# A change to a kernel

A Trainium2 kernel in Tile. Each change is traced through the code before it is run; then its result is given, and at the end why.

## The inputs

From the reference program:

~~~python
D_MODEL = 1024
BATCH = 1
SEQ = 256
DEPTH = 1
HEAD_DIM = 64
DIL_GROUPS = ((128, 1), (512, 4), (2048, 16))
A_HEADS_PER_GROUP = 4
A_HEADS = A_HEADS_PER_GROUP * len(DIL_GROUPS)
A_OUT = A_HEADS_PER_GROUP * HEAD_DIM
B_HEADS = 4
B_V_DIM = 2 * HEAD_DIM
B_OUT = B_HEADS * B_V_DIM
C_HEADS = 4
C_OUT = C_HEADS * HEAD_DIM
IDX_HEADS = 8
IDX_DIM = 64
TOPK_MAX = 256
D_FF = 2816
NUM_BUCKETS = 32
MAX_DISTANCE = 2048
BIAS_HEADS = A_HEADS + B_HEADS + C_HEADS
Q_BLOCK = 128
RMS_EPS = 1e-6
A_QKV_COLS = 3 * A_HEADS * HEAD_DIM
B_QK_COLS = 4 * B_HEADS * HEAD_DIM
B_V_COLS = B_HEADS * B_V_DIM
C_COLS = C_HEADS * HEAD_DIM + 2 * HEAD_DIM
IDX_COLS = IDX_HEADS * IDX_DIM + IDX_DIM + IDX_HEADS
GATE_COLS = 3 * D_MODEL
N_IN = A_QKV_COLS + B_QK_COLS + B_V_COLS + C_COLS + IDX_COLS + GATE_COLS
DEPTH_2 = 2
MEM_LEN = 256
MLA_HEADS = 8
MLA_NOPE = 64
MLA_ROPE = 32
MLA_V = 64
MLA_Q_RANK = 384
MLA_KV_RANK = 256
ROPE_BASE = 10000.0
NSA_HEADS = 8
NSA_KV_HEADS = 2
NSA_DH = 64
def setup_inputs(seed=0):
    out = dict(first_inputs(seed))
    for name, value in second_inputs(seed + 1).items():
        if name != "x":
            out[name + "_2"] = value
    return out
def setup_inputs(seed=0):
    import zlib
    import numpy as np
    out = dict(_drawn_inputs(seed))
    spreads = {}
    factors = {'diff_lambda': 6.145,
     'ffn2_norm': 3.001,
     'ln_in_g_2': 2.715,
     'ln_mem_g_2': 8.0,
     'ln_mem_b_2': 5.563,
     'mla_cq_g_2': 8.0,
     'mla_ckv_g_2': 8.0,
     'nsa_pe_k_2': 8.0,
     'nsa_w1_k_2': 3.304,
     'nsa_b1_k_2': 8.0,
     'nsa_w2_k_2': 3.446,
     'nsa_pe_v_2': 8.0,
     'nsa_b1_v_2': 8.0,
     'ffn_conv_b_2': 6.474}
    for name, (base, spread) in spreads.items():
        noise = np.random.default_rng([zlib.crc32(name.encode()), seed]).standard_normal(out[name].shape)
        drawn = base * np.exp(spread * noise) if base else spread * noise
        out[name] = __import__('jax').numpy.asarray(drawn.astype(out[name].dtype))
    for name, factor in factors.items():
        out[name] = (out[name] * factor).astype(out[name].dtype)
    return out
~~~

## The kernel

This version passes the check below. Parts that the changes do not touch are left out, as marked.

~~~python
import math
from contextlib import ExitStack
import numpy as np
import concourse.bacc as bacc
import concourse.bass as bass
import concourse.tile as tile
from concourse import bass_utils, mybir
F32 = mybir.dt.float32
F32R = mybir.dt.float32r
BF16 = mybir.dt.bfloat16
AF = mybir.ActivationFunctionType
ALU = mybir.AluOpType
AX = mybir.AxisListType.X
S = 256
D = 1024
DFF = 2816
NEG = -float(2.0 ** 100)
SENT = -3.0e38
ALPHA = 4.0 ** 0.25
DIL = ((128, 1), (512, 4), (2048, 16))
P = 128
NRAW, NSPLIT, NPT, CV = 2, 4, 4, 512
def cols(*rs):
    return np.concatenate([np.arange(a, b) for a, b in rs])
def weight_plan():
    r = np.arange
    plan = {}
    for f in ("ffn1", "ffn2"):
        plan[f + "_gu"] = ((f + "_w_gate", f + "_w_up"), 0,
                           [cols((g * 256, g * 256 + 256), (DFF + g * 256, DFF + g * 256 + 256)) for g in range(11)], 4)
        plan[f + "_dn"] = (f + "_w_down", 0, [r(D)], 2)
    qa, ka, va = 0, 768, 1536
    b0 = 2304
    bv = b0 + 1024
    c0 = bv + 512
    ix = c0 + 384
    gt = ix + 584
    plan["in_idx"] = ("w_in", 0, [r(ix, ix + 512)], 4)
    plan["in_c"] = ("w_in", 0, [cols((c0, c0 + 320), (ix + 512, ix + 576), (c0 + 320, c0 + 384), (ix + 576, ix + 584))], 4)
    plan["in_aqk"] = ("w_in", 0, [r(qa + i * 512, qa + i * 512 + 512) for i in range(3)], 4)
    plan["in_v"] = ("w_in", 0, [r(va, va + 512), r(va + 512, va + 768), r(bv, bv + 512)], 4)
    plan["in_bqk"] = ("w_in", 0, [r(b0 + i * 512, b0 + i * 512 + 512) for i in range(2)], 4)
    plan["in_gate"] = ("w_in", 0, [r(gt + i * 512, gt + i * 512 + 512) for i in range(6)], 4)
    halves = [r(0, 512), r(512, 1024)]
    plan["br_ac"] = (("|", "w_branch_a", "w_branch_c"), 0, halves, 4)
    plan["br_b"] = ("w_branch_b", 0, halves, 4)
    plan["w_out"] = ("w_out", 0, halves, 4)
    nq = np.concatenate([cols((672 + h * 64, 672 + h * 64 + 64), (672 + (4 + h) * 64, 672 + (4 + h) * 64 + 64)) for h in range(4)])
    for l in range(2):
        L = str(l)
        plan["tok" + L] = ("w_in_2", l, [cols((0, 384), (1568, 1696)), cols((384, 672), (1824, 1976))], 4)
        plan["fea" + L] = ("w_in_2", l, [cols((1184, 1440)), nq[:256], nq[256:], cols((1440, 1568), (1696, 1824))], 8)
        plan["uq" + L] = ("mla_w_uq_2", l, [r(0, 384), r(384, 768)], 3)
        plan["ukv" + L] = ("mla_w_ukv_2", l, [r(0, 1024)], 2)
        plan["out" + L] = ("w_out_2", l, halves, 4)
        plan["xq" + L] = ("xa_wq_2", l, [r(i * 256, i * 256 + 256) for i in range(4)], 8)
        plan["xk" + L] = ("xa_wkv_2", l, [r(i * 256, i * 256 + 256) for i in range(4)], 8)
        plan["xv" + L] = ("xa_wkv_2", l, [r(1024, 1536), r(1536, 2048)], 4)
        plan["xo" + L] = ("xa_wo_2", l, halves, 4)
        plan["ux" + L] = ("ffn_w_up_2", l, [cols((0, 256), (DFF, DFF + 256))], 4)
        plan["up" + L] = ("ffn_w_up_2", l, [cols((j * P, j * P + P), (DFF + j * P, DFF + j * P + P)) for j in range(2, 22)], 8)
        plan["dn" + L] = ("ffn_w_down_2", l, [r(D)], 2)
    return plan
def pack_weight(inp, entry):
    src, layer, groups, kc = entry
    if isinstance(src, tuple):
        if src[0] == "|":
            w = np.concatenate([inp[s][layer] for s in src[1:]], axis=0)
        else:
            w = np.concatenate([inp[s][layer] for s in src], axis=1)
    else:
        w = inp[src][layer]
    nk = w.shape[0] // P
    flat, info = [], []
    off = 0
    for g in groups:
        wg = w[:, g].reshape(nk, P, len(g))
        for k in range(0, nk, kc):
            p = np.ascontiguousarray(wg[k:k + kc].transpose(1, 0, 2))
            n = p.shape[1] * p.shape[2]
            info.append((off, n, p.shape[2]))
            off += p.size
            flat.append(p.reshape(-1))
    return np.concatenate(flat), info
VEC = ["ffn1_norm", "mix_norm", "ffn2_norm", "ln_in_g_2", "ln_in_b_2", "ln_mem_g_2", "ln_mem_b_2"]
VEC_L = ["ln1_g_2", "ln1_b_2", "ln2_g_2", "ln2_b_2", "ln3_g_2", "ln3_b_2"]
def rel_bucket(dist):
    n = np.maximum(dist, 0)
    nf = np.maximum(n, 1).astype(np.float32)
    large = 16 + (np.log(nf / np.float32(16)) / np.float32(math.log(128)) * np.float32(16)).astype(np.int32)
    return np.where(n < 16, n, np.minimum(large, 31))
# ... lines 92 to 132 left out
def pack(inp):
# ... lines 134 to 148 left out
        parts = [inp["mla_cq_g_2"][l].reshape(3, P).T, inp["mla_ckv_g_2"][l].reshape(2, P).T,
                 inp["nsa_b1_k_2"][l].reshape(P, 1), inp["nsa_b1_v_2"][l].reshape(P, 1)]
# ... lines 151 to 157 left out
        lps.append(np.concatenate(parts, axis=1))
    arrays["lpar"] = np.stack(lps)
    w1 = []
    for l in range(2):
        for s in "kv":
            w = inp["nsa_w1_" + s + "_2"][l].reshape(2, 16, 64, P)
            w1.append(w.transpose(0, 2, 1, 3).reshape(P, 16 * P))
    arrays["w1"] = np.stack(w1)
    arrays.update({"c_" + k: v for k, v in shape_constants().items()})
    return {k: np.ascontiguousarray(v) for k, v in arrays.items()}, where
class Kern:
    def __init__(self, tc, ctx, a, where):
        self.tc, self.nc, self.a, self.where = tc, tc.nc, a, where
        nc = self.nc
        pool = lambda n, b=1, **k: ctx.enter_context(tc.tile_pool(name=n, bufs=b, **k))
        self.cst = pool("cst")
        self.wp = pool("wp")
        self.act = pool("act")
        self.tmp = pool("tmp", 2)
        self.sm = pool("sm", 8)
        self.ps = pool("ps", 2, space=bass.MemoryType.PSUM)
        self.X = [self.act.tile([P, D], F32, name=f"X{t}") for t in range(2)]
        self.xT = [self.act.tile([P, 8, S], F32R, name="xT" + x) for x in "hl"]
        for t in range(2):
            nc.sync.dma_start(self.X[t], a["x"][t])
        self.ident = self.const("ident", [P, P], F32)
        self.identb = self.const("identb", [P, P], BF16)
        self.mhalf = self.cst.tile([P, 16], F32, name="mhalf")
# ... lines 186 to 188 left out
    def const(self, name, shape, dt, pool=None):
        t = (pool or self.cst).tile(shape, dt, name="c_" + name)
        self.nc.sync.dma_start(t, self.a["c_" + name])
        return t
    def acc(self, shape=(P, 512)):
        return self.ps.tile(list(shape), F32, name="acc", tag="acc", bufs=4)
    def mm(self, shape=(P, 512)):
        return self.ps.tile(list(shape), F32, name="mm", tag="mm", bufs=2)
    def tp(self, shape=(P, 512)):
        return self.ps.tile(list(shape), F32, name="tp", tag="tp", bufs=2)
    def small(self, n, name="sm"):
        return self.sm.tile([P, n], F32, name=name, tag=f"sm{n}")
    def later(self, f):
        if f is not None:
            self.deferred.append(f)
    def flush(self):
        fs, self.deferred = self.deferred, []
        for f in fs:
            f()
    def fill(self, n=1):
        for _ in range(n):
            if self.jobs:
                self.jobs.pop(0)()
    def weave(self, gens, fills=(), skew=0):
        gens, fills = list(gens), list(fills)
        total, done, used = 3 * len(gens), 0, 0
        live = []
        def stage(g):
            nonlocal done, used
            ok = next(g, None) is not None
            done += 1
            while used < len(fills) and used * total < done * len(fills):
                fills[used]()
                used += 1
            return ok
# ... lines 224 to 231 left out
            used += 1
    def piece(self, name, i, pool=None):
        nc = self.nc
        off, n, width = self.where[name][i]
        src = self.a["w_" + name]
        raw = self.wp.tile([P, 2048], F32, name="wraw", tag="wraw", bufs=NRAW)
        hi, lo = [(pool or self.wp).tile([P, 2048], F32R, name="w" + x, tag="w" + x, bufs=2 if pool else NSPLIT)
                  for x in ("hi", "lo")]
        nc.sync.dma_start(raw[:, :n], bass.AP(tensor=src.tensor, offset=src.offset + off, ap=[[n, P], [1, n]]))
        for j in range(0, n, CV):
            e = min(n, j + CV)
            self.split(hi[:, j:e], lo[:, j:e], raw[:, j:e])
        v = lambda z: z[:, :n].rearrange("p (c n) -> p c n", n=width)
        return v(hi), v(lo)
    def product(self, out, pairs, first=True, last=True):
        n = len(pairs)
        for i, (x, y) in enumerate(((0, 0), (0, 1), (1, 0))):
            for j, (L, R) in enumerate(pairs):
                self.nc.tensor.matmul(out, L[x], R[y], start=first and i == j == 0, stop=last and i == 2 and j == n - 1)
    def split(self, hi, lo, src):
        self.nc.scalar.activation(hi, src, AF.Copy)
        self.nc.vector.tensor_tensor(lo, src, hi, op=ALU.subtract)
    def gain(self, i):
        g = self.act.tile([P, D], F32, name="gain", tag="gain", bufs=2)
        v = self.a["vec"]
        self.nc.sync.dma_start(g, bass.AP(tensor=v.tensor, offset=v.offset + i * D, ap=[[0, P], [1, D]]))
        return g
    def power(self, src, scale, eps):
        n = src.shape[-1]
        v = self.small(n, "pv")
        self.nc.vector.tensor_scalar(v, src, scale, eps, op0=ALU.mult, op1=ALU.add)
        r = self.small(n, "pr")
        self.nc.gpsimd.tensor_tensor(r, v, self.mhalf[:, :n], op=ALU.pow)
        return r
    def rms_x(self, t, g):
        nc = self.nc
        xn = self.tmp.tile([P, D], F32, name="xn", tag="xn")
        ss = self.small(1, "ss")
        nc.scalar.activation(xn, self.X[t], AF.Square, accum_out=ss)
        r = self.power(ss, 1.0 / D, 1e-6)
        for j in range(2):
            sl = slice(j * 512, j * 512 + 512)
            nc.vector.scalar_tensor_tensor(xn[:, sl], self.X[t][:, sl], r, g[:, sl], op0=ALU.mult, op1=ALU.mult)
        return xn
    def layer_norm(self, x, g, b):
        nc = self.nc
        st = self.sm.tile([P, 2, 6], F32, name="st", tag="st")
# ... lines 279 to 287 left out
        return x
    def transpose(self, src, n):
        p = self.tp((P, n, P))
        for c in range(n):
            self.nc.tensor.transpose(p[:, c], src[:, c * P:(c + 1) * P], self.ident)
        return p
    def to_xT(self, t, src, dst=None):
        hi, lo = self.half(dst or self.xT, t)
        for j in range(2):
            p = self.transpose(src[:, j * 512:j * 512 + 512], 4)
            self.split(hi[:, j * 4:j * 4 + 4], lo[:, j * 4:j * 4 + 4], p)
    def half(self, xT, t):
        return [z[:, :, t * P:t * P + P] for z in xT]
    def hand_over(self, srcs, fills=1, both=False):
        self.to_xT(0, srcs[0])
        self.fill(fills)
        if both:
            self.to_xT(1, srcs[1])
        else:
            self.later(lambda: self.to_xT(1, srcs[1]))
    def units(self, name, xT, evac, groups=None, kp=2, outer="g"):
        info = self.where[name]
        ws = {}
        def unit(g, t):
            for gg in ([g] if outer == "g" else range(len(info) // kp)):
                if gg not in ws:
                    ws[gg] = [self.piece(name, gg * kp + k) for k in range(kp)]
            w = ws[g]
            width = info[g * kp][2]
            kc = info[g * kp][1] // width
            ps = self.mm()
            for k in range(kp):
                self.product(ps[:, :width], [([z[:, k * kc + c, t * P:t * P + P] for z in xT], [z[:, c] for z in w[k]])
                                             for c in range(kc)], k == 0, k == kp - 1)
            self.flush()
            self.later(evac(g, t, ps[:, :width]))
        gs = range(len(info) // kp) if groups is None else groups
        order = [(g, t) for g in gs for t in range(2)] if outer == "g" else [(g, t) for t in range(2) for g in gs]
        return [lambda g=g, t=t: unit(g, t) for g, t in order]
    def unitsT(self, name, xT, evac, groups=None):
        def unit(g):
            w = self.piece(name, g)
            ps = self.mm((P, 2, S))
            for f in range(2):
                self.product(ps[:, f], [([z[:, k, f * P:f * P + P] for z in w], [z[:, k] for z in xT]) for k in range(8)])
            self.flush()
            self.later(evac(g, ps))
        return [lambda g=g: unit(g) for g in (range(len(self.where[name])) if groups is None else groups)]
    def run(self, us):
        for u in us:
            u()
    def down_units(self, name, hT, accs, wk):
        pieces = {}
        def run(t, i):
            if i not in pieces:
                pieces[i] = self.piece(name, i, wk)
            w = pieces[i]
            for n in range(2):
                self.product(accs[t][n], [(hT(t, i, c), [z[:, c, n * 512:n * 512 + 512] for z in w]) for c in range(2)],
                             i == 0, i == 10)
        return run
    def swiglu(self, f, wk, norm, extra={}):
        nc = self.nc
        accs = [[self.acc() for n in range(2)] for t in range(2)]
        H, W = {}, {}
        def up(t, i):
            if i not in W:
                W[i] = [self.piece(f + "_gu", i * 2 + k) for k in range(2)]
            w = W[i]
            ps = self.mm()
            for k in range(2):
                self.product(ps, [([z[:, 4 * k + c, t * P:t * P + P] for z in self.xT], [z[:, c] for z in w[k]])
                                  for c in range(4)], k == 0, k == 1)
            self.flush()
            th = wk.tile([P, 256], F32, name="th", tag="th")
            nc.scalar.activation(th, ps[:, :256], AF.Tanh, scale=0.5)
            h1 = wk.tile([P, 256], F32, name="h1", tag="h1")
            nc.vector.scalar_tensor_tensor(h1, th, 1.0, ps[:, :256], op0=ALU.add, op1=ALU.mult)
            h2 = wk.tile([P, 256], F32, name="h2", tag="h2")
            nc.vector.tensor_tensor(h2, h1, ps[:, 256:], op=ALU.mult)
            def turn():
                p = self.transpose(h2, 2)
                hh, hl = H[t, i] = [wk.tile([P, 2, P], F32R, name="h" + x, tag=f"h{x}{t}", bufs=3) for x in "hl"]
                self.split(hh, hl, p)
            self.later(turn)
        dn = self.down_units(f + "_dn", lambda t, i, c: [z[:, c] for z in H[t, i]], accs, wk)
        def resid(t):
            for n in range(2):
                sl = slice(n * 512, n * 512 + 512)
                nc.vector.scalar_tensor_tensor(self.X[t][:, sl], accs[t][n], 0.25, self.X[t][:, sl],
                                               op0=ALU.mult, op1=ALU.add)
            return norm(t)
        for i in range(11):
            up(0, i)
            up(1, i)
            if i in extra:
                extra[i]()
            if i:
                dn(0, i - 1)
                if i < 10:
                    dn(1, i - 1)
        self.flush()
        dn(0, 10)
        r0 = resid(0)
        dn(1, 9)
        dn(1, 10)
        return r0, resid(1)
    def softmax_rows(self, ps, n, p, sums):
        nc = self.nc
        nm = self.small(4, "nm")
        nc.vector.tensor_reduce(nm[:, :n], ps, axis=AX, op=ALU.max, negate=True)
        for h in range(n):
            nc.scalar.activation(p[:, h], ps[:, h], AF.Exp, bias=nm[:, h:h + 1], accum_out=sums[:, h:h + 1])
    def p_transposed(self, p, n, wk, on_act=False):
        nc = self.nc
        pt = wk.tile([P, 4, P], F32, name="pt", tag="pt", bufs=NPT)
        t = self.transpose(p, n)
        if on_act:
            nc.scalar.activation(pt[:, :n], t, AF.Copy)
        else:
            nc.vector.tensor_copy(pt[:, :n], t)
        return pt
    def qk_norm(self, ps, nh, wk):
        nc = self.nc
        q = wk.tile([P, 512], F32, name="qn", tag="w2k", bufs=4)
        w = q[:, :nh * 64].rearrange("p (h e) -> p h e", e=64)
        nc.scalar.activation(q[:, :nh * 64], ps, AF.Square)
        ss = self.small(8, "ss8")
        nc.vector.tensor_reduce(ss[:, :nh], w, axis=AX, op=ALU.add)
        r = self.power(ss[:, :nh], 1.0 / 64, 1e-6)
        nc.vector.tensor_tensor(w, ps.rearrange("p (h e) -> p h e", e=64), r[:, :, None].to_broadcast([P, nh, 64]),
                                op=ALU.mult)
        return q
    def bias_tables(self, wk):
        nc = self.nc
        rb = wk.tile([32, 20], F32, name="rb")
        nc.sync.dma_start(rb, self.a["rel_bias"])
        big = wk.tile([P, 8, 384], F32, name="big", tag="late")
        oh = big[:32, :4]
        nc.sync.dma_start(oh, self.a["c_onehot"])
        self.udram = self.tc.dram_tile([20, 384], F32, name="udram")
        for i, (lo, hi) in enumerate(((0, 4), (4, 8), (8, 12), (12, 20))):
            p = self.tp()
            nc.tensor.matmul(p[:hi - lo, :384], rb[:, lo:hi], oh[:, i], start=True, stop=True)
            u, n = big[:8, 4 + i % 2], big[:8, 6 + i % 2]
            nc.sync.dma_start(n[:hi - lo], self.a["c_uneg"][lo:hi])
            nc.vector.tensor_tensor(u[:hi - lo], p[:hi - lo, :384], n[:hi - lo], op=ALU.add)
            nc.sync.dma_start(self.udram[lo:hi], u[:hi - lo])
    def bias_load(self, wk, sets):
        nc = self.nc
        u = self.udram
        hi = wk.tile([P, 6, S], F32R, name="bhi", tag="bhi")
        lo = wk.tile([P, 6, S], F32R, name="blo", tag="blo")
        at = 0
        for first, step, n in sets:
            raw = self.tmp.tile([P, 4, S], F32, name="hraw", tag="xn")
# ... lines 444 to 448 left out
    def bias_mm(self, ps, b):
        nc = self.nc
        nc.tensor.matmul(ps, self.flip, b[0], start=True, stop=False)
        nc.tensor.matmul(ps, self.flip, b[1], start=False, stop=False)
    def mixer_setup(self, wk):
        nc, a = self.nc, self.a
        flip = self.const("flip", [P, P], F32, wk)
        self.flip = wk.tile([P, P], F32R, name="flipr")
        nc.vector.tensor_copy(self.flip, flip)
        self.causal = self.const("causal", [P, S], F32, wk)
        qkg = self.qkg = wk.tile([P, 7], F32, name="qkg")
# ... lines 460 to 462 left out
        dl = wk.tile([P, 512], F32, name="dl", tag="w2k", bufs=4)
# ... lines 464 to 468 left out
        de = wk.tile([P, 2], F32, name="de")
        nc.vector.tensor_reduce(de, dp, axis=AX, op=ALU.add)
        nc.scalar.activation(de, de, AF.Exp)
        nlam = self.nlam = wk.tile([P, 1], F32, name="nlam")
# ... lines 473 to 475 left out
    def mixer(self, wk, norm):
        nc, a = self.nc, self.a
        xT, qkg = self.xT, None
        cb = wk.tile([P, 8, S], F32, name="cb", tag="cb")
        widx = wk.tile([P, 2, 8], F32, name="widx")
        va = wk.tile([P, 2, 768], F32, name="va")
        vb = wk.tile([P, 2, 512], F32, name="vb")
        vc = wk.tile([P, 2, 64], F32, name="vc")
        oa = wk.tile([P, 2, 256], F32, name="oa")
        oc = wk.tile([P, 2, 256], F32, name="oc")
        th = wk.tile([P, 2, 2 * D], F32, name="th")
        selb = [wk.tile([P, S], BF16, name=f"selb{t}") for t in range(2)]
        def scaled(dst, src, c):
            nc.scalar.activation(dst, src, AF.Identity, scale=self.qkg[:, c:c + 1])
        def ev_idx(g_, t, ps):
            q = wk.tile([P, 512], F32, name="qi", tag="w2k", bufs=4)
            nc.scalar.activation(q, ps, AF.Copy)
            def turn():
                p = self.transpose(q, 4)
                nc.vector.tensor_copy(cb[:, 0:4, t * P:t * P + P], p)
            return turn
        def ev_c(g_, t, ps):
            q = self.qk_norm(ps[:, :320], 5, wk)
            dup = wk.tile([P, 4, 64], F32, name="dup", tag="dup")
# ... lines 500 to 503 left out
            def turn():
                p = self.tp((P, 4, P))
                for c in range(2):
                    nc.tensor.transpose(p[:, c], q[:, c * P:c * P + P], self.ident)
                    nc.tensor.transpose(p[:, 2 + c], dup[:, 2 * c:2 * c + 2], self.ident)
                sl = slice(t * P, t * P + P)
                scaled(cb[:, 5:7, sl], p[:, 0:2], 4)
                scaled(cb[:, 7, sl], p[:, 2], 5)
                nc.vector.tensor_copy(cb[:, 4, sl], p[:, 3])
            return turn
        def ev_aqk(g_, t, ps):
            q = self.qk_norm(ps, 8, wk)
            def turn():
                p = self.transpose(q, 4)
                sl = slice(t * P, t * P + P)
                nq = min(max(6 - 4 * g_, 0), 4)
                if nq:
                    scaled(qka[:, g_ * 4:g_ * 4 + nq, sl], p[:, :nq], 0)
                if nq < 4:
                    nc.vector.tensor_scalar(qka[:, g_ * 4 + nq:g_ * 4 + 4, sl], p[:, nq:], self.qkg[:, 1:2], None,
                                            op0=ALU.mult)
            return turn
        def ev_v(g_, t, ps):
            dst = (va[:, t, :512], va[:, t, 512:], vb[:, t])[g_]
            nc.scalar.activation(dst, ps, AF.Copy)
        def nk(t):
            return (256, 0) if t else (128, 128)
        def index(t):
            n, c0 = nk(t)
            nh = 512 // n
            w = wk.tile([P, S], F32, name="sc", tag="sc", bufs=2)[:, :n]
            for k0 in range(0, 4, nh):
# ... lines 536 to 541 left out
                for i in range(2):
                    r = wk.tile([P, 512], F32, name="rl", tag="w2k", bufs=4).rearrange("p (c k) -> p c k", k=n)
# ... lines 544 to 554 left out
        def attend_c(t, bias):
# ... lines 556 to 566 left out
            for i in range(2):
                p = wk.tile([P, 512], F32, name="pc", tag="w2k", bufs=4)
# ... lines 569 to 584 left out
        def attend_a(s0, t, bias):
# ... lines 586 to 599 left out
            for i in range(2):
                pr = self.tmp.tile([P, D], F32, name="pa", tag="xn")
# ... lines 602 to 622 left out
            for i in range(2):
# ... lines 624 to 629 left out
                nc.vector.tensor_scalar(oa[:, t, (s0 + i) * 64:(s0 + i) * 64 + 64], o, ris[i], None, op0=ALU.mult)
        idx = self.units("in_idx", xT, ev_idx)
        idx[0]()
        self.mixer_setup(wk)
        qka = wk.tile([P, 12, S], F32, name="qka", tag="late")
        idx[1]()
        self.run(self.units("in_c", xT, ev_c))
        fills = self.units("in_aqk", xT, ev_aqk) + self.units("in_v", xT, ev_v)
        self.run(fills[:2])
        self.weave([index(0), index(1)], fills[2:5])
        bias = [b[:, :4] for b in self.bias_load(wk, [(16, 1, 4)])]
        self.weave([attend_c(0, bias), attend_c(1, bias)], fills[5:])
        bt = wk.tile([P, 8, S], F32, name="bt", tag="cb")
        def ev_bqk(g_, t, ps):
            q = self.qk_norm(ps, 8, wk)
            def turn():
                p = self.transpose(q, 4)
                scaled(bt[:, g_ * 4:g_ * 4 + 4, t * P:t * P + P], p, 2 + g_)
            return turn
        late = {}
        def ev_gate(g_, t, ps):
            i, n = divmod(g_, 2)
            dst = late["y"][:, t, n * 512:n * 512 + 512] if i == 2 else th[:, t, i * D + n * 512:i * D + n * 512 + 512]
            nc.scalar.activation(dst, ps, AF.Tanh, scale=0.5)
        fills = self.units("in_bqk", xT, ev_bqk) + self.units("in_gate", xT, ev_gate)
        for i, s in enumerate((0, 2)):
            bias = self.bias_load(wk, [(s, 4, 3), (s + 1, 4, 3)])
# ... lines 657 to 659 left out
        l = wk.tile([P, 3 * D], F32, name="late", tag="late")
        ob = l[:, :D].rearrange("p (t c) -> p t c", t=2)
        y = late["y"] = l[:, D:].rearrange("p (t c) -> p t c", t=2)
        def attend_b(h0, t, bias):
# ... lines 664 to 675 left out
            for i in range(2):
                p = wk.tile([P, 512], F32, name="pb", tag="w2k", bufs=4)
# ... lines 678 to 684 left out
                nc.vector.scalar_tensor_tensor(pm[:, 0], pm[:, 1], ri[:, 1:2], pm[:, 0], op0=ALU.mult, op1=ALU.add)
                ws.append(p)
            yield 1
            pts = [self.p_transposed(w, n // P, wk) for w in ws]
            yield 1
            for i in range(2):
# ... lines 691 to 694 left out
                nc.vector.tensor_copy(ob[:, t, hs], o)
        wac = {}
        def turn_ac(t):
            hi, lo = self.half(xT, t)
            p = self.tp((P, 4, P))
            for c in range(2):
                nc.tensor.transpose(p[:, c], oa[:, t, c * P:c * P + P], self.ident)
                nc.tensor.transpose(p[:, 2 + c], oc[:, t, c * P:c * P + P], self.ident)
            self.split(hi[:, 0:4], lo[:, 0:4], p)
        def branch_ac(n, t):
            if n not in wac:
                wac[n] = self.piece("br_ac", n)
            yy = y[:, t, n * 512:n * 512 + 512]
            for i in (1, 0):
                ps = self.mm()
                self.product(ps, [([z[:, k, t * P:t * P + P] for z in xT], [z[:, k] for z in wac[n]])
                                  for k in (2 * i, 2 * i + 1)])
                if i == 1:
                    nc.vector.scalar_tensor_tensor(yy, yy, 1.0, ps, op0=ALU.add, op1=ALU.mult)
                else:
                    ta = th[:, t, n * 512:n * 512 + 512]
                    nc.vector.scalar_tensor_tensor(ta, ta, 1.0, ps, op0=ALU.add, op1=ALU.mult)
                    nc.gpsimd.tensor_tensor(yy, yy, ta, op=ALU.add)
        def turn_b(t):
            hi, lo = self.half(xT, t)
            sq = wk.tile([P, 512], F32, name="sq", tag="w2k", bufs=4)
            nc.scalar.activation(sq, ob[:, t], AF.Square)
# ... lines 722 to 726 left out
            def turn():
                p = self.transpose(ob[:, t], 4)
                g = self.qkg[:, 6:7]
                nc.scalar.activation(hi[:, 4:8], p, AF.Identity, scale=g)
                nc.vector.scalar_tensor_tensor(lo[:, 4:8], p, g, hi[:, 4:8], op0=ALU.mult, op1=ALU.subtract)
            return turn
        bias = self.bias_load(wk, [(12, 1, 4)])
        self.weave([attend_b(0, 0, bias), attend_b(2, 0, bias)], fills)
        wb = {}
        def branch_b(n, t):
            if n not in wb:
                wb[n] = self.piece("br_b", n)
            yy = y[:, t, n * 512:n * 512 + 512]
            ps = self.mm()
            self.product(ps, [([z[:, 4 + c, t * P:t * P + P] for z in xT], [z[:, c] for z in wb[n]]) for c in range(4)])
            self.flush()
            b = th[:, t, D + n * 512:D + n * 512 + 512]
            nc.vector.scalar_tensor_tensor(b, b, 1.0, ps, op0=ALU.add, op1=ALU.mult)
            nc.vector.tensor_tensor(yy, yy, b, op=ALU.add)
        for t in range(2):
            turn_ac(t)
        fills = [lambda n=n, t=t: branch_ac(n, t) for n in range(2) for t in range(2)]
        first = turn_b(0)
        fills.insert(1, first)
# ... lines 751 to 756 left out
        def ev(n, t, ps):
            xs = self.X[t][:, n * 512:n * 512 + 512]
            nc.vector.scalar_tensor_tensor(xs, ps, 0.5, xs, op0=ALU.mult, op1=ALU.add)
            if n == 1:
                res.append(norm(t))
        us = self.units("w_out", xT, ev)
        branch_b(0, 1)
        self.to_xT(0, y[:, 0])
# ... lines 765 to 769 left out
    def out_norm(self, name, add, norm):
        res = []
        def ev(n, t, ps):
            add(t, n, ps, self.X[t][:, n * 512:n * 512 + 512])
            if n == 1:
                res.append(norm(t))
        self.run(self.units(name, self.xT, ev))
        return res
    def layer_params(self, l, wk):
        nc = self.nc
        lp = wk.tile([P, 263], F32, name="lp")
        nc.sync.dma_start(lp, self.a["lpar"][l][:, :263])
        self.cqg, self.ckvg, self.b1 = lp[:, 0:3], lp[:, 3:5], lp[:, 5:7]
        self.pe = lp[:, 7:71].rearrange("p (s h i) -> p s h i", s=2, h=2)
        self.w2k, self.w2v = lp[:, 71:199], lp[:, 199:263]
    def memory_units(self, l, memT, wk):
        nc = self.nc
        kv = self.kv[l] = self.tc.dram_tile([P, 8, 512], F32, name=f"kv{l}")
        def keep(i, ps):
            s = wk.tile([P, 512], F32, name="kvs", tag="kvs", bufs=2)
            nc.scalar.activation(s, ps, AF.Copy)
            nc.sync.dma_start(kv[:, i], s)
        us = self.unitsT(f"xk{l}", memT, lambda g, ps: keep(g, ps.rearrange("p f s -> p (f s)")))
        return us + self.units(f"xv{l}", memT, lambda g, t, ps: keep(4 + 2 * t + g, ps))
    def nsa_mla(self, l, wk, fills):
        nc, a = self.nc, self.a
        xT = self.xT
        self.layer_params(l, wk)
        rope = self.rope
        vm, qT, kT = {}, {}, {}
        nqT = wk.tile([P, 4, S], F32, name="nqT")
        skT = [wk.tile([P, S], F32, name=f"skT{i}") for i in range(2)]
        sv = [wk.tile([P, 2, P], F32, name=f"sv{i}") for i in range(2)]
        cT = wk.tile([P, 2, 5, S], F32R, name="cT", tag="ct")
        cT = [cT[:, x] for x in range(2)]
        kr = wk.tile([P, 2, 32], F32, name="kr")
        gate = wk.tile([P, 2, 24], F32, name="gate")
        kc2 = wk.tile([P, 2, 2, 15, 16], F32, name="kc2", tag="kc")
        om = [self.tmp.tile([P, D], F32, name="om", tag="xn") for t in range(2)]
        def rotate(dst, src, t, nh):
            C = rope[:, t, None, 0:32].to_broadcast([P, nh, 32])
            m = wk.tile([P, 4, 32], F32, name="rot", tag="rot", bufs=2)[:, :nh]
            w = wk.tile([P, 4, 32], F32, name="rot2", tag="rot2", bufs=2)[:, :nh]
            nc.vector.tensor_tensor(w, src, C, op=ALU.mult)
            for i in range(2):
                sn = rope[:, t, None, 32 + i * 16:48 + i * 16].to_broadcast([P, nh, 16])
                nc.vector.tensor_tensor(m[:, :, i * 16:i * 16 + 16], src[:, :, 16 - i * 16:32 - i * 16], sn, op=ALU.mult)
            nc.vector.tensor_tensor(dst, w, m, op=ALU.add)
        def latent(t, ps, n, g, c0):
            q = wk.tile([P, 512], F32, name="lat", tag="w2k", bufs=4)
# ... lines 820 to 823 left out
            def turn():
                p = self.transpose(q, n)
                for c in range(n):
                    hi, lo = [z[:, c0 + c, t * P:t * P + P] for z in cT]
                    nc.scalar.activation(hi, p[:, c], AF.Identity, scale=g[:, c:c + 1])
                    nc.vector.scalar_tensor_tensor(lo, p[:, c], g[:, c:c + 1], hi, op0=ALU.mult, op1=ALU.subtract)
            return turn
        def ev_tok(g, t, ps):
            if g == 0:
                nc.scalar.activation(sv[0][:, t], ps[:, 384:512], AF.Copy)
                return latent(t, ps[:, :384], 3, self.cqg, 0)
            turn = latent(t, ps[:, :256], 2, self.ckvg, 3)
            nc.scalar.activation(sv[1][:, t], ps[:, 288:416], AF.Copy)
            nc.scalar.activation(gate[:, t], ps[:, 416:440], AF.Tanh, scale=0.5)
            rotate(kr[:, t:t + 1], ps[:, None, 256:288], t, 1)
            nc.vector.tensor_scalar(gate[:, t], gate[:, t], 0.5, 0.5, op0=ALU.mult, op1=ALU.add)
            return turn
        def ev_fea(g, ps):
            if g in (1, 2):
                nc.scalar.activation(nqT[:, 2 * (g - 1):2 * g], ps, AF.Copy, scale=0.125)
            elif g == 3:
                for i in range(2):
                    nc.scalar.activation(skT[i], ps[:, i], AF.Copy)
            else:
                for s in range(2):
                    for gg in range(2):
# ... lines 850 to 855 left out
        def ev_uq(g, t, ps):
            if t == 0:
                qT[g] = wk.tile([96, 4, S], F32, name="qT", tag="qT")
            q = wk.tile([P, 4, 96], F32, name="q96", tag="q96", bufs=3)
# ... lines 860 to 862 left out
            def turn():
                p = self.tp((96, 4, P))
                for h in range(4):
                    nc.tensor.transpose(p[:, h], q[:, h], self.ident)
                nc.scalar.activation(qT[g][:, :, t * P:t * P + P], p, AF.Copy, scale=96 ** -0.5)
            return turn
        wkv = []
        def ukv(g, t):
            if not wkv:
                wkv.append(self.piece(f"ukv{l}", 0))
            w = wkv[0]
            if t == 0:
                kT[g] = wk.tile([96, 4, S], F32, name="kT", tag="kT")
                vm[g] = wk.tile([P, 2, 4, 64], F32, name="vm", tag="vm")
            ps = self.mm()
            self.product(ps, [([z[:, 3 + c, t * P:t * P + P] for z in cT], [z[:, c, g * 512:g * 512 + 512] for z in w])
                              for c in range(2)])
            self.flush()
            k = wk.tile([P, 4, 96], F32, name="k96", tag="q96", bufs=3)
            v = ps.rearrange("p (h e) -> p h e", e=P)
            nc.scalar.activation(k[:, :, 0:64], v[:, :, 0:64], AF.Copy)
            nc.vector.tensor_copy(vm[g][:, t], v[:, :, 64:128])
            nc.gpsimd.tensor_copy(k[:, :, 64:96], kr[:, t:t + 1].to_broadcast([P, 4, 32]))
            def turn():
                p = self.tp((96, 4, P))
                for h in range(4):
                    nc.tensor.transpose(p[:, h], k[:, h], self.ident)
                nc.vector.tensor_copy(kT[g][:, :, t * P:t * P + P], p)
            self.later(turn)
        def pv(o, pt, nh, n, v):
            for h in range(nh):
                for k in range(n // P):
                    nc.tensor.matmul(o[:, h], pt[:, h * (n // P) + k], v(k, h), start=k == 0, stop=k == n // P - 1)
        def attend_mla(g, t, h0):
            n = 256 if t else 128
            nh = 512 // n
            ps = self.acc((P, nh, n))
# ... lines 900 to 902 left out
            p = wk.tile([P, 512], F32, name="pm", tag="w2k", bufs=4)
# ... lines 904 to 910 left out
            o = self.tp((P, nh, 64))
            pv(o, pt, nh, n, lambda k, h: vm[g][:, k, h0 + h])
            c0 = (4 * g + h0) * 64
            nc.vector.tensor_tensor(om[t][:, c0:c0 + nh * 64].rearrange("p (h e) -> p h e", e=64), o,
                                    ri[:, :nh, None].to_broadcast([P, nh, 64]), op=ALU.mult)
        def weigh(t, o, f, r0, nh, first):
            dst = om[t][:, 512:].rearrange("p (g r e) -> p g r e", g=2, e=64)[:, :, r0:r0 + nh]
            fb = f[:, :, :, None].to_broadcast([P, 2, nh, 64])
            if first:
                nc.vector.tensor_tensor(dst, o, fb, op=ALU.mult)
            else:
                m = wk.tile([P, 512], F32, name="wo", tag="w2k", bufs=4)
                m = m[:, :nh * P].rearrange("p (g r e) -> p g r e", g=2, e=64)
                nc.vector.tensor_tensor(m, o, fb, op=ALU.mult)
                nc.gpsimd.tensor_tensor(dst, dst, m, op=ALU.add)
        def gates(t, b, r0, nh):
            return gate[:, t].rearrange("p (g r b) -> p b g r", g=2, b=3)[:, b, :, r0:r0 + nh]
        def attend_nsa(t, r0, b):
            n, c0 = (256, 0) if t else (128, 128)
            nh = 512 // n
            pss = [self.acc((P, nh, n)) for i in range(2)]
# ... lines 932 to 942 left out
            for i in range(2):
                p = wk.tile([P, 512], F32, name="pm", tag="w2k", bufs=4)
                self.softmax_rows(pss[i], nh, p.rearrange("p (h k) -> p h k", k=n), sums[:, i * nh:i * nh + nh])
                prs.append(p)
            f3 = f[:, :2 * nh].rearrange("p (g r) -> p g r", g=2)
            nc.vector.reciprocal(f[:, :2 * nh], sums[:, :2 * nh])
# ... lines 949 to 953 left out
            for i in range(2):
                pv(o[:, i], pts[i], nh, n, lambda k, h: sv[b][:, k, i * 64:i * 64 + 64])
            weigh(t, o, f3, r0, nh, b == 0)
        cmp = {}
        def compress():
            hid = wk.tile([P, 2, 2, 16], F32, name="hid")
            tmp = wk.tile([P, 2, 2, 16], F32, name="hidt")
            raw = wk.tile([32, 2, P], F32, name="hraw")
            nc.vector.memset(hid, 0.0)
            for s in range(2):
                w1 = self.wp.tile([P, 2048], F32, name="w1", tag="wraw", bufs=NRAW)
# ... lines 965 to 983 left out
            kcmp = wk.tile([P, 2, 16], F32, name="kcmp")
            nc.vector.tensor_copy(kcmp, ps)
            rep = wk.tile([P, 2, 4, 16], F32, name="rep")
# ... lines 987 to 990 left out
            vbd = wk.tile([P, 8, 64], F32, name="vbd", tag="kc")
# ... lines 992 to 994 left out
        def attend_cmp(t):
# ... lines 996 to 1004 left out
            p = wk.tile([P, 8, 16], F32, name="pcm", tag="pcm", bufs=2)
# ... lines 1006 to 1040 left out
    def memory_attend(self, l, wk, fills):
        nc, xT = self.nc, self.xT
        kv = wk.tile([P, 8, 512], F32, name="kv")
# ... lines 1044 to 1046 left out
        qT = wk.tile([P, 8, S], F32, name="xqT")
        us = self.unitsT(f"xq{l}", xT, lambda g, ps: nc.scalar.activation(qT[:, 2 * g:2 * g + 2], ps, AF.Copy,
                                                                          scale=0.0625) and None)
        def attend(h0, t):
# ... lines 1051 to 1055 left out
            p = wk.tile([P, 2, S], F32, name="px", tag="w2k", bufs=4)
# ... lines 1057 to 1075 left out
    def conv_ffn(self, l, cw, wk, norm):
        nc, xT = self.nc, self.xT
        accs = [[self.acc() for n in range(2)] for t in range(2)]
        H = {}
        def ev(j, ps):
            us = [wk.tile([P, S], F32, name=n, tag=n) for n in ("ug", "ua")]
# ... lines 1082 to 1090 left out
            th = wk.tile([P, S], F32, name="th", tag="th")
# ... lines 1092 to 1094 left out
            hh, hl = H[j] = [wk.tile([P, S], F32R, name="h" + x, tag="h" + x, bufs=6) for x in "hl"]
# ... lines 1096 to 1098 left out
        def resid(t):
            for n in range(2):
                xs = self.X[t][:, n * 512:n * 512 + 512]
                nc.vector.scalar_tensor_tensor(xs, xs, ALPHA, accs[t][n], op0=ALU.mult, op1=ALU.add)
            return norm(t)
        turned = [self.tp((P, 2, S)) for j in range(2)]
        def ev_x(g_, t, ps):
            u = wk.tile([P, 512], F32, name="ux", tag="ux")
            nc.scalar.activation(u, ps, AF.Copy)
            def turn():
                for j in range(2):
                    for f in range(2):
                        c = (2 * f + j) * P
                        nc.tensor.transpose(turned[j][:, f, t * P:t * P + P], u[:, c:c + P], self.ident)
                    if t == 1:
                        ev(j, turned[j])
            return turn
# ... lines 1116 to 1129 left out
def deep(nc):
    return lambda t, n, ps, xs: nc.vector.scalar_tensor_tensor(xs, xs, ALPHA, ps, op0=ALU.mult, op1=ALU.add)
def program(tc, a, where, out, upto=99):
    nc = tc.nc
    with ExitStack() as ctx:
        K = Kern(tc, ctx, a, where)
        def rms(i):
            g = K.gain(i)
            return lambda t: K.rms_x(t, g)
        def ln(i):
            g, b = K.gain(i), K.gain(i + 1)
            return lambda t: K.layer_norm(K.X[t], g, b)
        def stop(n):
            if upto == n:
                K.flush()
                for t in range(2):
                    nc.sync.dma_start(out[t], K.X[t])
            return upto <= n
        g = K.gain(0)
        K.hand_over([K.rms_x(t, g) for t in range(2)])
        with tc.tile_pool(name="f1", bufs=2) as wk:
# ... lines 1151 to 1153 left out
        with tc.tile_pool(name="mx", bufs=1) as wk:
# ... lines 1155 to 1157 left out
        b2 = ctx.enter_context(tc.tile_pool(name="b2", bufs=1))
# ... lines 1159 to 1164 left out
        memT = [b2.tile([P, 8, S], F32R, name="mT" + x) for x in "hl"]
        with tc.tile_pool(name="f2", bufs=2) as wk:
            g, b = K.gain(5), K.gain(6)
            extra = {}
            for t in range(2):
                m = K.tmp.tile([P, D], F32, name="mem", tag="xn")
# ... lines 1171 to 1182 left out
        for l in range(2):
            with tc.tile_pool(name=f"nm{l}", bufs=1) as w:
# ... lines 1185 to 1193 left out
            with tc.tile_pool(name=f"xa{l}", bufs=1) as w:
# ... lines 1195 to 1198 left out
            with tc.tile_pool(name=f"ff{l}", bufs=2) as w:
                cw = w.tile([P, 4, 44], F32, name="cw", bufs=1)
# ... lines 1201 to 1206 left out
                    def last(t):
                        norm(t)
                        nc.sync.dma_start(out[t], K.X[t])
# ... lines 1210 to 1212 left out
def build(arrays, where, upto=99):
    nc = bacc.Bacc("TRN2", target_bir_lowering=False, num_devices=1)
    a = {k: nc.dram_tensor(k, v.shape, mybir.dt.from_np(v.dtype), kind="ExternalInput").ap() for k, v in arrays.items()}
    out = nc.dram_tensor("out", (2, P, D), F32, kind="ExternalOutput").ap()
    with tile.TileContext(nc) as tc:
        program(tc, a, where, out, upto)
    return nc
def kernel(**inputs):
    inp = {k: np.asarray(v) for k, v in inputs.items()}
    arrays, where = pack(inp)
    nc = build(arrays, where)
    res = bass_utils.run_bass_kernel_spmd(nc, [arrays], core_ids=[0])
    return res.results[0]["out"].reshape(1, S, D)
~~~

## The check

Each version is built for the chip and then run in the instruction-level simulator with its race detector on. The run must end, and the outputs must be finite and agree with the reference within bounds. A version can fail by a data race, a semaphore race, a deadlock, NaN or inf, wrong values, a read of memory that it has not written, or a refusal by the build. The simulator fills memory that was never written with NaN and refuses most reads of bytes that still belong to an earlier tile. Tile gives a tile its slot at its first write; tiles of one tag take their slots in the order in which the code first writes them, while other ready work may be reordered; a deadlock over slots is found when the kernel is built.

## Change 1, to the kernel above

~~~diff
--- before.py
+++ after.py
@@ -19,7 +19,7 @@
 ALPHA = 4.0 ** 0.25
 DIL = ((128, 1), (512, 4), (2048, 16))
 P = 128
-NRAW, NSPLIT, NPT, CV = 2, 4, 4, 512
+NRAW, NSPLIT, NPT, CV = 2, 8, 4, 1024
 def cols(*rs):
     return np.concatenate([np.arange(a, b) for a, b in rs])
 def weight_plan():
@@ -235,14 +235,21 @@
         off, n, width = self.where[name][i]
         src = self.a["w_" + name]
         raw = self.wp.tile([P, 2048], F32, name="wraw", tag="wraw", bufs=NRAW)
-        hi, lo = [(pool or self.wp).tile([P, 2048], F32R, name="w" + x, tag="w" + x, bufs=2 if pool else NSPLIT)
+        nc.sync.dma_start(raw[:, :n], bass.AP(tensor=src.tensor, offset=src.offset + off, ap=[[n, P], [1, n]]))
+        per = 1024 // width
+        parts = []
+        for j in range(0, n, per * width):
+            e = min(n - j, per * width)
+            hl = [(pool or self.wp).tile([P, 1024], F32R, name="w" + x, tag="w" + x, bufs=4 if pool else NSPLIT)
                   for x in ("hi", "lo")]
-        nc.sync.dma_start(raw[:, :n], bass.AP(tensor=src.tensor, offset=src.offset + off, ap=[[n, P], [1, n]]))
-        for j in range(0, n, CV):
-            e = min(n, j + CV)
-            self.split(hi[:, j:e], lo[:, j:e], raw[:, j:e])
-        v = lambda z: z[:, :n].rearrange("p (c n) -> p c n", n=width)
-        return v(hi), v(lo)
+            for k in range(0, e, CV):
+                m = min(e, k + CV)
+                self.split(hl[0][:, k:m], hl[1][:, k:m], raw[:, j + k:j + m])
+            parts.append(hl)
+        def at(c, lo=0, hi=None):
+            o = c % per * width
+            return [z[:, o + lo:o + (width if hi is None else hi)] for z in parts[c // per]]
+        return at
     def product(self, out, pairs, first=True, last=True):
         n = len(pairs)
         for i, (x, y) in enumerate(((0, 0), (0, 1), (1, 0))):
@@ -317,7 +324,7 @@
             kc = info[g * kp][1] // width
             ps = self.mm()
             for k in range(kp):
-                self.product(ps[:, :width], [([z[:, k * kc + c, t * P:t * P + P] for z in xT], [z[:, c] for z in w[k]])
+                self.product(ps[:, :width], [([z[:, k * kc + c, t * P:t * P + P] for z in xT], w[k](c))
                                              for c in range(kc)], k == 0, k == kp - 1)
             self.flush()
             self.later(evac(g, t, ps[:, :width]))
@@ -329,7 +336,7 @@
             w = self.piece(name, g)
             ps = self.mm((P, 2, S))
             for f in range(2):
-                self.product(ps[:, f], [([z[:, k, f * P:f * P + P] for z in w], [z[:, k] for z in xT]) for k in range(8)])
+                self.product(ps[:, f], [(w(k, f * P, f * P + P), [z[:, k] for z in xT]) for k in range(8)])
             self.flush()
             self.later(evac(g, ps))
         return [lambda g=g: unit(g) for g in (range(len(self.where[name])) if groups is None else groups)]
@@ -343,7 +350,7 @@
                 pieces[i] = self.piece(name, i, wk)
             w = pieces[i]
             for n in range(2):
-                self.product(accs[t][n], [(hT(t, i, c), [z[:, c, n * 512:n * 512 + 512] for z in w]) for c in range(2)],
+                self.product(accs[t][n], [(hT(t, i, c), w(c, n * 512, n * 512 + 512)) for c in range(2)],
                              i == 0, i == 10)
         return run
     def swiglu(self, f, wk, norm, extra={}):
@@ -356,7 +363,7 @@
             w = W[i]
             ps = self.mm()
             for k in range(2):
-                self.product(ps, [([z[:, 4 * k + c, t * P:t * P + P] for z in self.xT], [z[:, c] for z in w[k]])
+                self.product(ps, [([z[:, 4 * k + c, t * P:t * P + P] for z in self.xT], w[k](c))
                                   for c in range(4)], k == 0, k == 1)
             self.flush()
             th = wk.tile([P, 256], F32, name="th", tag="th")
@@ -707,7 +714,7 @@
             yy = y[:, t, n * 512:n * 512 + 512]
             for i in (1, 0):
                 ps = self.mm()
-                self.product(ps, [([z[:, k, t * P:t * P + P] for z in xT], [z[:, k] for z in wac[n]])
+                self.product(ps, [([z[:, k, t * P:t * P + P] for z in xT], wac[n](k))
                                   for k in (2 * i, 2 * i + 1)])
                 if i == 1:
                     nc.vector.scalar_tensor_tensor(yy, yy, 1.0, ps, op0=ALU.add, op1=ALU.mult)
@@ -738,7 +745,7 @@
                 wb[n] = self.piece("br_b", n)
             yy = y[:, t, n * 512:n * 512 + 512]
             ps = self.mm()
-            self.product(ps, [([z[:, 4 + c, t * P:t * P + P] for z in xT], [z[:, c] for z in wb[n]]) for c in range(4)])
+            self.product(ps, [([z[:, 4 + c, t * P:t * P + P] for z in xT], wb[n](c)) for c in range(4)])
             self.flush()
             b = th[:, t, D + n * 512:D + n * 512 + 512]
             nc.vector.scalar_tensor_tensor(b, b, 1.0, ps, op0=ALU.add, op1=ALU.mult)
@@ -875,7 +882,7 @@
                 kT[g] = wk.tile([96, 4, S], F32, name="kT", tag="kT")
                 vm[g] = wk.tile([P, 2, 4, 64], F32, name="vm", tag="vm")
             ps = self.mm()
-            self.product(ps, [([z[:, 3 + c, t * P:t * P + P] for z in cT], [z[:, c, g * 512:g * 512 + 512] for z in w])
+            self.product(ps, [([z[:, 3 + c, t * P:t * P + P] for z in cT], w(c, g * 512, g * 512 + 512))
                               for c in range(2)])
             self.flush()
             k = wk.tile([P, 4, 96], F32, name="k96", tag="q96", bufs=3)
~~~

### Trace

1. The diff, in order.
- Constants: `NSPLIT` 4 to 8, `CV` 512 to 1024; `NRAW` and `NPT` stay.
- `piece`: tags `whi`/`wlo` now hold [P, 1024] F32R tiles, 8 slots in `self.wp` or 4 in a given pool. The DMA into `wraw` moves ahead of their `tile()` calls. Each piece becomes a list `parts`, and the return value is the function `at(c, lo, hi)`.
- `units`: right operand is `w[k](c)`.
- `unitsT`: left operand is `w(k, f * P, f * P + P)`.
- `down_units`: right operand is `w(c, n * 512, n * 512 + 512)`.
- `swiglu.up`: right operand is `w[k](c)`.
- `branch_ac`: `wac[n](k)`. `branch_b`: `wb[n](c)`.
- `ukv`: `w(c, g * 512, g * 512 + 512)`.
No PSUM tile or hand-written semaphore changes.

2. Space. Each of `whi` and `wlo` took 4 * 2048 * 4 = 32768 bytes per partition in `self.wp`; now it takes 8 * 1024 * 4 = 32768. In a passed pool it was 2 * 8192 = 16384 and is now 4 * 4096 = 16384. Both are multiples of the padding, so growth is zero. One tag always has one buffer count inside one pool: every call without `pool` uses `NSPLIT`, every call with one uses 4.

3. Are chunk boundaries always row boundaries, and is each chunk within 1024 columns? `per = 1024 // width`, chunk `per * width`. The widths from `weight_plan` give:
- 512, kc 4: n 2048, per 2, chunks [0,1024) and [1024,2048).
- 1024, kc 2 (`dn`, `ukv`): per 1, two chunks of 1024.
- 256, kc 8: per 4, two chunks of 1024. The 256-wide group of `in_v` has kc 4, n 1024, one chunk.
- 456 (`in_c`: 320+64+64+8): n 1824, per 2, two chunks of 912.
- 440 (`tok`, second group: 288+152): n 1760, two chunks of 880.
- 384 (`uq`, kc 3): n 1152, per 2, chunk 768 and then 384.
No width exceeds 1024, so `per` is never 0, and no piece has more than two parts.

4. Does the inner split write exactly what `at` reads? `e = min(n - j, per * width)` is now a length, not an end. For `uq`, j=0 gives e=768 and j=768 gives min(384, 768)=384. With CV 1024 the inner loop runs once, k=0, m=e: it writes `hl[0][:, 0:e]` and `hl[1][:, 0:e]` from `raw[:, j:j+e]`. Second trip: raw[768:1152] into columns 0..383 of the new pair. The raw columns were all loaded by `raw[:, :n]`. Source, hi and lo slices have equal length in every case. The columns above e (912..1023, say) are unwritten, which raises the question for the next step.

5. Can `at` touch an unwritten column or the wrong chunk? `o = c % per * width` parses as `(c % per) * width`. For 456: c=0 reads part 0 [0,456), c=1 part 0 [456,912), c=2 part 1 [0,456), c=3 part 1 [456,912). The highest column is 911, written. For 440 the highest is 879. For 384: c=2 goes to `parts[1]`, [0,384), exactly its written length. For width 1024: c=1 goes to `parts[1]`, with o=0. For width 256: c=7 gives `parts[1]`, o=768, end 1024. Old column c*width equals j plus o each time, so the values are those of the previous view.

6. Sub-ranges. In `unitsT`, f=1, k=5: part 1, o=256, columns 384..511, the old `z[:, 5, 128:256]`. In `down_units`, n=1: `o + 512 : o + 1024` in part c. In `ukv`, g=1: the same. The explicit `hi` is relative to the row start and added to `o`, so `o+lo:o+hi` has 128 or 512 columns. The inner names `lo` and `hi` are parameters of `at`; nothing outside them is needed, because tiles now live in `hl`.

7. Order within a pair. `hl` is built for x in ("hi", "lo") and `at` iterates `parts[c // per]`, so it returns [hi, lo]. `product` takes `L[x]`, `R[y]` over (0,0), (0,1), (1,0): hi*hi, hi*lo, lo*hi on both sides. In `unitsT` the weight sits on the left, and L[1] is its lo. The operands are 2-D F32R SBUF slices, stationary 128 columns and moving at most 512, legal as before. Output widths match: `ps[:, :width]` against a width-long slice.

8. Closure capture: `per`, `width` and `parts` are locals of each `piece` call. No later piece rebinds them. The loop variables `k` and `c` are evaluated when the comprehension runs, and `w[k](c)` is called at once.

9. Slots: could eight halves be too few where four pieces sufficed? Each piece draws at most two halves per tag, so any set of four live pieces needs at most 8. `swiglu.up`: i=0 takes 2 pieces, 4 halves; i=1 takes the other 4; i=2 reuses the first four after the matmuls of `up(1, 0)`, which precede it in code. At i=10 the pattern is the same. `units` with `kp=2` and two groups loaded together: 4 pieces, 8 halves. A one-part piece takes fewer. An older half's last reader is never placed after the allocation that needs it unless that held for whole pieces too.

10. The pool case has four halves. `dn(0, i-1)` loads piece i-1 and `dn(1, i-1)` finishes it. The tail is tightest: `dn(0, 9)` loads piece 9, `dn(0, 10)` loads piece 10, then `dn(1, 9)` reads 9. Pieces 9 and 10 hold 4 halves, while piece 8 ended in `dn(1, 8)` at i=9. No cycle. The matching order in `conv_ffn` is left out; two old full-piece slots equal four halves there as well.

11. `wraw` with 2 slots: the raw tile is read by both parts' splits and released after the second. The second part's split may wait for its half slot while keeping raw. Those slots are freed by matmuls of earlier pieces, whose raws are already consumed, so with the slot capacity of step 9 that wait ends. Moving the DMA above the `tile()` calls changes no first write, as Tile gives slots at first write.

12. The wider split: `nc.scalar.activation(hi, src, AF.Copy)` over up to 1024 SBUF columns, far below the 64K limit that the Trainium skill's ScalarE activation page gives. The VectorE subtract reads raw and hi, both from partition 0, so no quadrant mismatch. Its read of hi follows the ScalarE write by a tracked dependency on the same tile; no access escapes tracking.

13. Other consumers of `piece`: the printed ones are `units`, `unitsT`, `down_units`, `up`, `branch_ac`, `branch_b` and `ukv`, all converted. Omitted parts of the mixer, `nsa_mla`, `conv_ffn` and `program` are not visible; the printed lines show no remaining `for z in w` on a piece.

14. Weighing. No fault follows from the printed lines. The riskiest new access is the short last chunk of `uq`, and `parts[c // per]` with `o = c % per * width` reads only the 384 columns written by the trip with `e = min(n - j, per * width)`. The slot capacity is held by two halves per piece against doubled counts. The forecast is that this version passes.

Verdict before the run: it passes the check (chance of passing: 95 in 100).

### Result

The version passed the check.

## Why change 1 passed

A near version deadlocked:

~~~text
DeadlockException: Deadlock detected!
Tile gain_12985 (needed by I-12986, InstDMACopy from kernel.py::257) is waiting for a slot of tag 'gain' (without tag= or offset=, a tile's tag is its name) of pool 'act' (bufs=2); all of that tag's slots are held by gain_12346, gain_12348.
Tile whi_11858 (needed by I-11861, InstActivation from kernel.py::252) is waiting for a slot of tag 'whi' (without tag= or offset=, a tile's tag is its name) of pool 'wp' (bufs=3); all of that tag's slots are held by whi_11392, whi_11689, whi_11701.
[cut]
~~~

From that version to this one (the hunks that bear on the fault; 7 others are left out):

~~~diff
--- before.py
+++ after.py
@@ -20,5 +20,5 @@
 DIL = ((128, 1), (512, 4), (2048, 16))
 P = 128
-NRAW, NSPLIT, NPT, CV = 3, 3, 4, 512
+NRAW, NSPLIT, NPT, CV = 2, 8, 4, 1024
 def cols(*rs):
     return np.concatenate([np.arange(a, b) for a, b in rs])
@@ -236,12 +236,19 @@
         src = self.a["w_" + name]
         raw = self.wp.tile([P, 2048], F32, name="wraw", tag="wraw", bufs=NRAW)
-        hi, lo = [(pool or self.wp).tile([P, 2048], F32R, name="w" + x, tag="w" + x, bufs=2 if pool else NSPLIT)
+        nc.sync.dma_start(raw[:, :n], bass.AP(tensor=src.tensor, offset=src.offset + off, ap=[[n, P], [1, n]]))
+        per = 1024 // width
+        parts = []
+        for j in range(0, n, per * width):
+            e = min(n - j, per * width)
+            hl = [(pool or self.wp).tile([P, 1024], F32R, name="w" + x, tag="w" + x, bufs=4 if pool else NSPLIT)
                   for x in ("hi", "lo")]
-        nc.sync.dma_start(raw[:, :n], bass.AP(tensor=src.tensor, offset=src.offset + off, ap=[[n, P], [1, n]]))
-        for j in range(0, n, CV):
-            e = min(n, j + CV)
-            self.split(hi[:, j:e], lo[:, j:e], raw[:, j:e])
-        v = lambda z: z[:, :n].rearrange("p (c n) -> p c n", n=width)
-        return v(hi), v(lo)
+            for k in range(0, e, CV):
+                m = min(e, k + CV)
+                self.split(hl[0][:, k:m], hl[1][:, k:m], raw[:, j + k:j + m])
+            parts.append(hl)
+        def at(c, lo=0, hi=None):
+            o = c % per * width
+            return [z[:, o + lo:o + (width if hi is None else hi)] for z in parts[c // per]]
+        return at
     def product(self, out, pairs, first=True, last=True):
         n = len(pairs)
~~~

The place most likely to break was the supply of `whi`/`wlo` slots. The check's description says that a tile takes its slot at its first write and that a deadlock over slots is found at the build; the message shows one, with every slot of the tag held by earlier tiles.

The near version had `NRAW, NSPLIT, NPT, CV = 3, 3, 4, 512`, so `self.wp` had three whole-piece slots. Its message shows `whi_11858`, first written by an activation (the one in `split`), waiting while `whi_11392`, `whi_11689` and `whi_11701` hold all three. So a fourth piece was needed while three were live.

The passing version has `NSPLIT` 8 with [P, 1024] tiles. A piece has n at most 2048 and yields at most two parts, so four pieces always fit. That equals the four whole slots of the passing kernel, in the same 32768 bytes per tag.

The message names no readers, and some of the calls that use pieces are left out. The `gain` wait is likely downstream. Restoring four pieces alone in the near version is not run; `NRAW` and the piece layout differ too.

On a chip. No chip run of this version is shown, and a pass in the simulator leaves that open.

The trace in hindsight. Step 9 decided it: at most two halves per piece, so eight halves carry any four live pieces. Step 10 does the same for the passed pool, where pieces 9 and 10 fill four halves after `dn(1, 8)` has ended piece 8. The recounts hold: widths 456, 440 and 384 give chunks of 912, 880 and 768 then 384.

Step 10 leaves the order in `conv_ffn` open and step 13 the unseen consumers of `piece`; the pass settles both for the build and the simulator. Step 11 argues that the raw wait ends without treating `w1`, which shares tag `wraw` inside the partly omitted `compress`; the pass settles that too.

To carry over. When a weight buffer is cut into smaller tiles, count slots in whole pieces: it is enough that parts per piece times the most pieces live at once does not exceed the new slot count, and each column read must fall in the part that wrote it.
